# A change to a kernel

A Trainium2 kernel in Tile for eight cores. Each change is traced through the code before it is run; then its result is given, and at the end why.

## The inputs

From the reference program:

~~~python
D_MODEL = 1024
BATCH = 1
SEQ = 1024
DEPTH = 1
DILATED_PATTERNS = ((128, 1), (512, 4), (2048, 16))
N_GROUPS = len(DILATED_PATTERNS)
HEADS_PER_GROUP = 4
N_HEADS_A = N_GROUPS * HEADS_PER_GROUP
HEAD_DIM = 128
QKV_WIDTH = N_HEADS_A * HEAD_DIM
ATTN_OUT = HEADS_PER_GROUP * HEAD_DIM
CONV_DIM = D_MODEL
CONV_WIDTH = 31
D_FF = 2816
FFN_CONV_WIDTH = 3
N_BUCKETS = 32
MAX_DISTANCE = 2048
IN_WIDTH = 3 * QKV_WIDTH + 2 * CONV_DIM + 2 * D_MODEL
RMS_EPS = 1e-6
LN_EPS = 1e-5
NEG_INF = -1e30
kernel_name = "hybrid_dilated_attn_conformer_convffn"
_drawn_inputs = setup_float32
def setup_float32(seed: int = 0) -> dict:
    key = jax.random.key(0)
    ks = jax.random.split(key, 24)
    f32 = jnp.float32
    nrm = lambda k, shape, scale: jax.random.normal(k, shape, f32) * scale
    gain = lambda k, shape: 1.0 + 0.05 * jax.random.normal(k, shape, f32)
    return {
        "x": jax.random.normal(ks[0], (BATCH, SEQ, D_MODEL), f32),
        "w_in": nrm(ks[1], (DEPTH, D_MODEL, IN_WIDTH), D_MODEL ** -0.5),
        "b_gate": nrm(ks[2], (DEPTH, 2 * D_MODEL), 0.02),
        "rel_bias": nrm(ks[3], (N_BUCKETS, N_HEADS_A), 0.5),
        "w_attn_out": nrm(ks[4], (DEPTH, ATTN_OUT, D_MODEL), ATTN_OUT ** -0.5),
        "conv_dw_w": nrm(ks[5], (DEPTH, CONV_WIDTH, CONV_DIM), CONV_WIDTH ** -0.5),
        "conv_dw_b": nrm(ks[6], (DEPTH, CONV_DIM), 0.02),
        "conv_ln_g": gain(ks[7], (DEPTH, CONV_DIM)),
        "conv_ln_b": nrm(ks[8], (DEPTH, CONV_DIM), 0.02),
        "conv_pw_w": nrm(ks[9], (DEPTH, CONV_DIM, D_MODEL), CONV_DIM ** -0.5),
        "w_out": nrm(ks[10], (DEPTH, D_MODEL, D_MODEL), D_MODEL ** -0.5),
        "norm_mix_pre": gain(ks[11], (DEPTH, D_MODEL)),
        "norm_mix_post": gain(ks[12], (DEPTH, D_MODEL)),
        "norm_ffn_pre": gain(ks[13], (DEPTH, D_MODEL)),
        "norm_ffn_post": gain(ks[14], (DEPTH, D_MODEL)),
        "w_up": nrm(ks[15], (DEPTH, D_MODEL, 2 * D_FF), D_MODEL ** -0.5),
        "ffn_conv_w": nrm(ks[16], (DEPTH, FFN_CONV_WIDTH, 2 * D_FF), FFN_CONV_WIDTH ** -0.5),
        "ffn_conv_b": nrm(ks[17], (DEPTH, 2 * D_FF), 0.02),
        "w_down": nrm(ks[18], (DEPTH, D_FF, D_MODEL), D_FF ** -0.5),
    }
def setup_float32(seed=0):
    import zlib
    import numpy as np
    out = dict(_drawn_inputs(seed))
    spreads = {}
    factors = {'b_gate': 8.0, 'conv_ln_b': 3.492, 'ffn_conv_b': 3.476}
    for name, (base, spread) in spreads.items():
        noise = np.random.default_rng([zlib.crc32(name.encode()), seed]).standard_normal(out[name].shape)
        drawn = base * np.exp(spread * noise) if base else spread * noise
        out[name] = __import__('jax').numpy.asarray(drawn.astype(out[name].dtype))
    for name, factor in factors.items():
        out[name] = (out[name] * factor).astype(out[name].dtype)
    return out
def setup_inputs():
    return {k: jnp.asarray(v).astype(jnp.bfloat16) for k, v in setup_float32(0).items()}
~~~

## The kernel

This version passes the check below.

~~~python
from contextlib import ExitStack
import math
import numpy as np
import ml_dtypes
import concourse.bass as bass
import concourse.tile as tile
import concourse.replica_groups as rgs
from concourse import mybir
BF = mybir.dt.bfloat16
F32 = mybir.dt.float32
ACT = mybir.ActivationFunctionType
ALU = mybir.AluOpType
AX = mybir.AxisListType
GROUPS = [list(range(8))]
P = 128
K8 = 8
TK = 130
ARMS = 512
NPE = 13
NDV = 13
NPO = 5
TAGS = {
    "wglu": "xs_b", "crecv": "an", "ohs": "w_ao", "bc": "w_pw0", "tg": "sendC", "xo_h": "cs", "xo_tok": "t1", "g_post": "cs",
    "x1": "recv_c", "mixed": "hoT", "x1t": "sq", "fin": "tz", "h2": "zc", "h2n": "hoT", "nmu2": "rv", "var": "rv",
    "wd0": "w_g0", "wd1": "w_g1", "wd2": "w_g2", "wd3": "w_g3", "wd4": "w_pw0", "wd5": "w_pw1",
    "fu": "th", "accP": "th", "every0": "w_ao", "every1": "w_o0", "ft": "accD", "dg": "pT1", "R": "pe1", "hN": "xs_a", "jk0": "pe0", "jk1": "pe1",
    "wu0": "wu0", "wu1": "hT", "wu2": "xs_b", "wu3": "wk", "wu4": "wv", "wu5": "xs_a", "wu6": "wq", "wu7": "diag",
    "wu8": "wu0", "wu9": "hT", "wu10": "xs_b",
    "ac0": "qT", "ac1": "kT", "ac2": "kv0", "ad0": "vt", "ad1": "pT0", "ad2": "pT1", "ge0": "B", "ge1": "cn", "ge2": "sendC",
}
BUFS = {"sq": 2, "rv": 2}
XN = ("pe0", "pe1", "pT0", "pT1")
XW = 640
def input_shard_spec():
    return {}
def _bucket(d):
    me = 16
    df = np.maximum(d, 1).astype(np.float32)
    large = me + (np.log(df / np.float32(me)) / np.float32(math.log(2048 / me)) * np.float32(16)).astype(np.int32)
    large = np.minimum(large, 31)
    return np.where(d < me, d, large)
def _onehot():
    tab = np.zeros((33, 5 * XW), np.float32)
    for t in range(5):
        for y in range(XW):
            dl = 511 - y
            if t == 0:
                d, r = 2 * dl, 1
            elif t == 1:
                d, r = 2 * dl - 1, 1
            elif t == 2:
                d, r = 2 * dl + 1, 1
            elif t == 3:
                d, r = 2 * dl, 4
            else:
                d, r = 2 * dl, 16
            ok = d >= 0 and d % r == 0 and d // r <= 128
            tab[int(_bucket(np.array([d]))[0]) if ok else 32, t * XW + y] = 1.0
    return tab.astype(ml_dtypes.bfloat16)
def kernel(tc, ins, outs):
    nc = tc.nc
    V, S, T, G, Q = nc.vector, nc.scalar, nc.tensor, nc.gpsimd, nc.sync
    st = ExitStack()
    pid = nc.partition_id()
    par = pid % 2
    oth = (pid + 1) % 2
    slot = pid // 2
    x = ins["x"]
    w_in = ins["w_in"][0]
    out = outs[0][0]
    ident_c = nc.inline_tensor(np.eye(128).astype(ml_dtypes.bfloat16), name="ident_c")
    rev_c = nc.inline_tensor(np.eye(128)[::-1].astype(ml_dtypes.bfloat16), name="rev_c")
    oh_c = nc.inline_tensor(_onehot(), name="oh_c")
    hm = np.ones((8, 128), np.float32)
    hm[0] = 0.0
    hm_c = nc.inline_tensor(hm, name="hm_c")
    dram = st.enter_context(tc.tile_pool(name="dr", bufs=1, space=bass.MemoryType.DRAM))
    sb = st.enter_context(tc.tile_pool(name="sb", bufs=1))
    def mk(shape, dt, name, tag=None, bufs=1):
        return sb.tile(list(shape), dt, name=name, tag=TAGS.get(name, tag or name), bufs=BUFS.get(TAGS[name], 1) if name in TAGS else bufs)
    hT = mk([P, K8, 512], BF, name="hT")
    wq3 = [mk([P, K8, 3, P], BF, name="w" + c) for c in "qkv"]
    diag = mk([P, NPE, P], BF, name="diag")
    cn = mk([P, 30 + 1024], BF, name="cn")
    B = mk([P, 1408], BF, name="B")
    ident = mk([P, P], BF, name="ident")
    rev = mk([P, P], BF, name="rev")
    vecA = mk([P, 8], F32, name="vecA")
    vecB = mk([P, 32], F32, name="vecB")
    ones = mk([P, P], BF, name="ones")
    vecT = mk([P, 232], F32, name="vecT")
    xoT = mk([P, K8, TK], BF, name="xoT")
    hoT = mk([P, K8, TK], BF, name="hoT")
    recv_c = mk([P, K8, TK], BF, name="recv_c")
    recv_a = mk([P, K8, 65], BF, name="recv_a")
    hmask = mk([P, 1], F32, name="hmask")
    V.memset(ones[:], 1.0 / 1024)
    I32 = mybir.dt.int32
    MAGIC = float(0x5F3759DF)
    HS = math.sqrt(0.375)
    def rsqrt(out, v, n, name):
        y = mk([P, n], F32, name="qy" + name, tag="qy" + str(n), bufs=2)
        a = mk([P, n], F32, name="qa" + name, tag="qa" + str(n), bufs=2)
        V.tensor_scalar(out=y[:].bitcast(I32), in0=v.bitcast(I32), scalar1=-0.5, scalar2=MAGIC, op0=ALU.mult, op1=ALU.add)
        V.scalar_tensor_tensor(out=a[:], in0=y[:], scalar=HS, in1=y[:], op0=ALU.mult, op1=ALU.mult)
        V.tensor_tensor(out=a[:], in0=a[:], in1=v, op=ALU.mult)
        V.scalar_tensor_tensor(out=a[:], in0=a[:], scalar=-HS * 10.0 / 3.0, in1=a[:], op0=ALU.add, op1=ALU.mult)
        V.scalar_tensor_tensor(out=out, in0=a[:], scalar=1.875, in1=y[:], op0=ALU.add, op1=ALU.mult)
    st.enter_context(tc.manual_schedule(engines={mybir.EngineType.PE, mybir.EngineType.Activation, mybir.EngineType.DVE, mybir.EngineType.SP}))
    def rows(ap):
        return ap.rearrange("(r c) -> r c", c=P)
    xr = x[0].rearrange("(l two) d -> two l d", two=2)
    xs = mk([P, 4, 1024], BF, name="xs_a")
    wglu = mk([P, K8, 2, 2 * P], BF, name="wglu")
    wv = w_in[:, 0:4608].rearrange("(k p) (s j c) -> j p k s c", p=P, s=9, j=4)
    wg = w_in[:, 4608:6656].rearrange("(k p) (s j c) -> j p k s c", p=P, s=2, j=4)
    vec0 = mk([8, P], BF, name="vec0")
    vec1 = mk([32, P], BF, name="vec1")
    vec2 = mk([128, P], BF, name="vec2")
    vec3 = mk([96, P], BF, name="vec3")
    rbj = mk([33, 3], BF, name="rbj")
    xo_tok = mk([P, 1024], BF, name="xo_tok")
    xo_h = mk([2, 1024], BF, name="xo_h")
    ohs = mk([33, 4 * XW], BF, name="ohs")
    bc = mk([1, 4 * XW], BF, name="bc")
    big = []
    def ld(out, in_, depth=3):
        d = Q.dma_start(out=out, in_=in_)
        if len(big) >= depth:
            tc.add_manual_dep(d.ins, big[-depth].ins.name, mybir.DependencyInfo(mybir.DependencyClass.Sync, mybir.DependencyReason.DATA), reason="bound the load backlog")
        big.append(d)
    S.dma_start(out=ident[:], in_=ident_c[:])
    S.dma_start(out=vec0[:], in_=rows(ins["norm_mix_pre"][0]))
    for n in range(4):
        ld(out=xs[:, n, :], in_=xr[bass.ds(par, 1), n * P:(n + 1) * P, :].rearrange("o l d -> (o l) d"))
    for h in range(4):
        for s in (1, 0):
            ld(out=wglu[:, 2 * h:2 * h + 2, s, :], in_=wg[bass.ds(slot, 1), :, 2 * h:2 * h + 2, s, :].rearrange("o p k c -> (o p) k c"), depth=5)
    glu_last = big[-1]
    for s in (6, 7, 8, 3, 0, 4, 1, 5, 2):
        ld(out=wq3[s // 3][:, :, s % 3, :], in_=wv[bass.ds(slot, 1), :, :, s, :].rearrange("o p k c -> (o p) k c"))
    V.memset(rbj[:], -1e30)
    G.dma_start(out=rbj[0:32, :], in_=ins["rel_bias"].rearrange("b (g j) -> j b g", j=4)[bass.ds(slot, 1), :, :].rearrange("o b g -> (o b) g"), allow_slow_non_contiguous=True)
    gl = G.dma_start(out=rev[:], in_=rev_c[:])
    tc.add_manual_dep(gl.ins, glu_last.ins.name, mybir.DependencyInfo(mybir.DependencyClass.Sync, mybir.DependencyReason.DATA), reason="the GLU weights go first")
    G.dma_start(out=ohs[:, 0:XW], in_=oh_c[:, 0:XW])
    G.dma_start(out=ohs[:, XW:2 * XW], in_=oh_c[:, :].rearrange("b (t y) -> t b y", t=5)[bass.ds(par + 1, 1), :, :].rearrange("o b y -> (o b) y"))
    G.dma_start(out=ohs[:, 2 * XW:4 * XW], in_=oh_c[:, 3 * XW:5 * XW])
    G.dma_start(out=vec1[1:32, :], in_=ins["conv_dw_w"][0].rearrange("t (j c) -> j t c", c=P)[bass.ds(pid, 1), :, :].rearrange("o t c -> (o t) c"))
    G.dma_start(out=vec1[0:1, :], in_=rows(ins["conv_dw_b"][0])[bass.ds(pid, 1), :])
    wz = mk([P, 512], BF, name="wz")
    V.memset(wz[:], 0.0)
    def warm(n, pw_):
        for _ in range(n):
            T.matmul(pw_[:], lhsT=wz[:, 0:P], rhs=wz[:], start=True, stop=True)
    ps_cm = tc.tile_pool(name="ps", bufs=1, space=bass.MemoryType.PSUM)
    ps = ps_cm.__enter__()
    def mm_ps(shape=(P, 512), dt=F32):
        return ps.tile(list(shape), dt, name="mm", tag="mm", bufs=3)
    def tr_ps(shape):
        return ps.tile(list(shape), BF, name="tr", tag="tr", bufs=1)
    tv = mm_ps([P, 8], BF)
    T.transpose(tv[:], vec0[:], ident[0:8, 0:8])
    V.tensor_copy(out=vecA[:], in_=tv[:])
    gpre = vecA[:, 0:8]
    lng = vecT[:, 0:8]
    lnb = vecT[:, 8:16]
    gpost = vecT[:, 16:24]
    bgate = vecT[:, 24:40]
    gffn = vecT[:, 40:48]
    fcw = vecT[:, 48:180]
    fcb = vecT[:, 180:224]
    dww = vecB[:, 1:32]
    dwb = mk([P, 1], F32, name="dwb")
    def vec1_cm():
        tv1 = mm_ps([P, 32], BF)
        T.transpose(tv1[:], vec1[:], ident[0:32, 0:32])
        V.tensor_scalar(out=vecB[:], in0=tv1[:], scalar1=0.5, scalar2=None, op0=ALU.mult)
        V.tensor_copy(out=dwb[:], in_=tv1[:, 0:1])
        for t0, t1_ in ((0, 6), (6, NPE)):
            G.tensor_tensor(out=diag[:, t0:t1_, :], in0=ident[:].unsqueeze(1).to_broadcast([P, t1_ - t0, P]),
                            in1=dww[:, t0:t1_].unsqueeze(2).to_broadcast([P, t1_ - t0, P]), op=ALU.mult)
    scr = dram.tile([1, 4 * XW], BF, name="scr")
    cuts = sorted(set(range(0, 4 * XW, 512)) | set(range(0, 4 * XW, XW)) | {4 * XW})
    bps = {}
    def bias_mm(h):
        bps[h] = ps.tile([P, 1536], F32, name="bps", tag="sp", bufs=1)
        for a, b in zip(cuts, cuts[1:]):
            if (a >= 1536) == (h == 1):
                g = (0, 0, 1, 2)[a // XW]
                T.matmul(bps[h][0:1, a - 1536 * h:b - 1536 * h], lhsT=rbj[:, g:g + 1], rhs=ohs[:, a:b], start=True, stop=True, skip_group_check=True)
    def bias_ev(h):
        a, b = ((0, 1536), (1536, 4 * XW))[h]
        S.copy(out=bc[0:1, a:b], in_=bps[h][0:1, 0:b - a])
    def bias_st():
        S.dma_start(out=scr[:], in_=bc[:])
    def bias_ld():
        for (c, t, tt) in ((0, 0, 1), (256, 1, 1), (512, 2, 2), (896, 3, 3)):
            n = 128 * (tt + 1)
            off = t * XW + 511 - 128 * tt - 127
            a0 = scr[0, off:off + n]
            Q.dma_start(out=B[:, c:c + n], in_=bass.AP(a0.tensor, a0.offset, [[1, P], [1, n]]))
    G.dma_start(out=xo_tok[:], in_=x[0][bass.ds(pid * 128, 128), :])
    G.dma_start(out=xo_h[:], in_=x[0][bass.ds(((pid + 7) % 8) * 128 + 126, 2), :])
    V.memset(vec2[:], 0.0)
    G.dma_start(out=vec2[0:8, :], in_=rows(ins["conv_ln_g"][0]))
    G.dma_start(out=vec2[8:16, :], in_=rows(ins["conv_ln_b"][0]))
    G.dma_start(out=vec2[16:24, :], in_=rows(ins["norm_mix_post"][0]))
    G.dma_start(out=vec2[24:40, :], in_=rows(ins["b_gate"][0]))
    G.dma_start(out=vec2[40:48, :], in_=rows(ins["norm_ffn_pre"][0]))
    fw = ins["ffn_conv_w"][0].flatten().rearrange("(r c) -> r c", c=P)
    G.dma_start(out=vec2[48:128, :], in_=fw[0:80, :])
    G.dma_start(out=vec3[0:52, :], in_=fw[80:132, :])
    G.dma_start(out=vec3[52:96, :], in_=rows(ins["ffn_conv_b"][0]))
    G.dma_start(out=hmask[:], in_=hm_c[:].rearrange("r (p o) -> r p o", o=1)[bass.ds(pid, 1), :, :].rearrange("r p o -> (r p) o"), allow_slow_non_contiguous=True)
    epsT = mk([P, 1], F32, name="epsT")
    V.memset(epsT[:], 1e-6)
    ssx = mk([P, 4], F32, name="ssx")
    rsx = mk([P, 4], F32, name="rsx")
    def sumsq(n, e):
        junk = mk([P, 1024], BF, name="junk", tag=XN[n % 4])
        if e is V:
            V.tensor_tensor_reduce(out=junk[:], in0=xs[:, n, :], in1=xs[:, n, :], op0=ALU.mult, op1=ALU.add, scale=1.0 / 1024, scalar=0.0, accum_out=ssx[:, n:n + 1])
        else:
            S.activation(out=junk[:], in_=xs[:, n, :], func=ACT.Square, scale=1.0 / 32, accum_out=ssx[:, n:n + 1])
    def rstd4():
        S.activation(out=rsx[:], in_=ssx[:], func=ACT.Abs_reciprocal_sqrt, bias=epsT[:])
    PG = {}
    c2 = mk([P, 2, 512], BF, name="c2")
    crecv = mk([P, 512], BF, name="crecv")
    kvr = mk([P, 2, 512], BF, name="kvr")
    cn2 = cn[:, 30:30 + 1024].rearrange("p (l two) -> p two l", two=2)
    tgs = {}
    def glu_ev1(b):
        pv, pg = PG[b]
        tg = tgs[b] = mk([P, 512], BF, name="tg", tag="tg", bufs=2)
        V.tensor_tensor(out=pg[:], in0=pg[:], in1=R[:], op=ALU.mult)
        S.activation(out=tg[:], in_=pg[:], func=ACT.Tanh, scale=0.5)
    def glu_ev2(b):
        pv, pg = PG[b]
        V.scalar_tensor_tensor(out=c2[:, b, :], in0=tgs[b][:], scalar=1.0, in1=pv[:], op0=ALU.add, op1=ALU.mult)
        V.tensor_tensor(out=c2[:, b, :], in0=c2[:, b, :], in1=R[:], op=ALU.mult)
    cc_cm = tc.collective(replica_groups=GROUPS, shared_outs=[crecv[:], kvr[:], recv_c[:], recv_a[:]], sems=4)
    cc = cc_cm.__enter__()
    def pair_send(i, dst, src_of):
        for arm in tc.SwitchCoreId([mybir.EngineType.Pool], n=ARMS):
            rank = arm.logical % 8
            phys = rgs.logical_to_physical_core_id(arm.logical - rank + (rank ^ 1), arm.node_id_4)
            mask = rgs.get_dma_mask_from_physical(arm.pa.phys, phys)
            assert bin(mask).count("1") == 16
            to = rgs.CoreAddress.from_physical(phys)
            cc.remote_dma(dst, src_of(rank % 2), remote_sem=cc.sems[i], pid=to.pnc, routing_id=to.rid, dma_engine_mask=mask)
        cc.wait_inc(cc.sems[i], 16, acquire=[dst])
    def a2a(i, dst, src):
        inc = cc.remote_dma_broadcast_einops(dst, src, remote_sem=cc.sems[i], rearrange="R p S f -> S p R f")
        cc.wait_inc(cc.sems[i], inc, acquire=[dst])
    qT = mk([P, 3, 512], BF, name="qT")
    kT = mk([P, 2, 512], BF, name="kT")
    kv0 = mk([P, 2, 512], BF, name="kv0")
    vt = mk([P, 2, 4, P], BF, name="vt")
    def kproj(g):
        pk = mm_ps()
        for k in range(8):
            T.matmul(pk[:], lhsT=wq3[1][:, k, g, :], rhs=hN[:, k, :], start=(k == 0), stop=(k == 7))
        S.copy(out=kv0[:, 0, :] if g == 0 else kT[:, g - 1, :], in_=pk[:])
    def qproj(g):
        pq = mm_ps()
        for k in range(8):
            T.matmul(pq[:], lhsT=wq3[0][:, k, g, :], rhs=hN[:, k, :], start=(k == 0), stop=(k == 7))
        S.mul(out=qT[:, g, :], in_=pq[:], mul=float(128 ** -0.5))
    def vproj(n):
        pvv = mm_ps()
        for k in range(8):
            T.matmul(pvv[:, 0:384], lhsT=hT[:, k, n * P:(n + 1) * P], rhs=wq3[2][:, k, :, :], start=(k == 0), stop=(k == 7))
        S.activation(out=kv0[:, 1, n * P:(n + 1) * P], in_=pvv[:, 0:128], func=ACT.Copy, scale=rsx[:, n:n + 1])
        S.activation(out=vt[:, :, n, :], in_=pvv[:, 128:384].rearrange("p (g c) -> p g c", g=2), func=ACT.Copy, scale=rsx[:, n:n + 1])
    V.memset(cn[:, 0:30], 0.0)
    pre = mk([P, 1], F32, name="pre")
    S.activation(out=pre[:], in_=epsT[:], func=ACT.Abs_reciprocal_sqrt)
    sumsq(0, S)
    sumsq(1, V)
    sumsq(2, S)
    tpa = ps.tile([P, 6, 512], BF, name="tpa", tag="sp", bufs=1)
    tpb = mm_ps([P, 2, 512], BF)
    tk = [tpb[:, k, :] for k in range(2)] + [tpa[:, k, :] for k in range(6)]
    for n in range(4):
        for k in range(8):
            T.transpose(tk[k][:, n * P:(n + 1) * P], xs[:, n, k * P:(k + 1) * P], ident[:])
    sumsq(3, S)
    rstd4()
    for k in (2, 5):
        S.activation(out=hT[:, k, :], in_=tk[k], func=ACT.Copy, scale=gpre[:, k:k + 1])
    def hev(k):
        V.tensor_scalar(out=hT[:, k, :], in0=tk[k], scalar1=gpre[:, k:k + 1], scalar2=None, op0=ALU.mult)
    for k in (0, 1, 3, 4):
        hev(k)
    dg = mk([P, 4, P], BF, name="dg")
    for n in range(4):
        V.tensor_scalar(out=dg[:, n, :], in0=ident[:], scalar1=rsx[:, n:n + 1], scalar2=1024.0, op0=ALU.mult, op1=ALU.mult)
    for k in (6, 7):
        hev(k)
    R = mk([P, 512], BF, name="R")
    pg0 = ps.tile([P, 512], F32, name="pg", tag="tr", bufs=1)
    pv0 = ps.tile([P, 512], F32, name="pv", tag="po", bufs=1)
    pg1 = mm_ps()
    pv1 = mm_ps()
    PG[0], PG[1] = (pv0, pg0), (pv1, pg1)
    def glu_mm(pp, k, s, b):
        T.matmul(pp[:], lhsT=wglu[:, k, s, b * P:(b + 1) * P], rhs=hT[:, k, :], start=(k == 0), stop=(k == 7))
    for k in range(8):
        glu_mm(pg0, k, 1, 0)
        glu_mm(pv0, k, 0, 0)
        glu_mm(pg1, k, 1, 1)
        if k == 5:
            pR = mm_ps()
            T.matmul(pR[:], lhsT=ones[:], rhs=dg[:].rearrange("p n c -> p (n c)"), start=True, stop=True)
            S.copy(out=R[:], in_=pR[:])
    for k in range(8):
        glu_mm(pv1, k, 0, 1)
    hN = mk([P, K8, 512], BF, name="hN")
    wup = ins["w_up"][0].rearrange("(k p) (s c) -> p k s c", p=P, s=2)
    wdn = ins["w_down"][0].rearrange("(k p) c -> p k c", p=P)
    WU, WD = {}, {}
    def load_up(j, b0, nb):
        w = mk([P, K8, 2, nb * P], BF, name="wu%d" % j)
        for s in range(2):
            for h in range(nb // 2):
                ld(out=w[:, :, s, h * 256:(h + 1) * 256], in_=wup[:, :, s, b0 * P + h * 256:b0 * P + (h + 1) * 256])
        for b in range(nb):
            WU[b0 + b] = (w, b * P)
    def load_down(j):
        nb = min(4, 22 - 4 * j)
        w = mk([P, nb, 1024], BF, name="wd%d" % j)
        for h in range(0, nb, 2):
            ld(out=w[:, h:h + 2, :], in_=wdn[:, 4 * j + h:4 * j + h + 2, :])
        for b in range(nb):
            WD[4 * j + b] = w[:, b, :]
    def tiles(n):
        tl = []
        lo = max(0, n - 1)
        for kk in range(lo, n + 1):
            tl.append((0, 0, kk, 0 + kk - (n - 1), 0))
        for kk in range(lo, n + 1):
            tl.append((0, 1, kk, 2 + kk - (n - 1), 3))
        for kk in range(max(0, n - 2), n + 1):
            tl.append((1, 2, kk, 4 + kk - (n - 2), 1))
        for kk in range(0, n + 1):
            tl.append((2, 3, kk, 7 + kk - (n - 3), 2))
        return tl
    KK = {0: kv0[:, 0, :], 1: kvr[:, 0, :], 2: kT[:, 0, :], 3: kT[:, 1, :]}
    VV = {0: lambda t: kv0[:, 1, t * P:(t + 1) * P], 3: lambda t: kvr[:, 1, t * P:(t + 1) * P],
          1: lambda t: vt[:, 0, t, :], 2: lambda t: vt[:, 1, t, :]}
    SP, PEX, RL, PT, NT = {}, {}, {}, {}, {}
    def scores(n):
        tl = tiles(n)
        sp = ps.tile([P, 1536], F32, name="sp", tag="sp", bufs=1)
        def runs(key):
            r = []
            for i, e in enumerate(tl):
                if r and i % 4 != 0 and key(tl[i - 1], e):
                    r[-1][1] += 1
                else:
                    r.append([i, 1])
            return r
        for i, c in runs(lambda a, b: b[3] == a[3] + 1):
            T.matmul(sp[:, i * P:(i + c) * P], lhsT=rev[:], rhs=B[:, tl[i][3] * P:(tl[i][3] + c) * P],
                     start=(i % 4 == 0), stop=False, skip_group_check=True)
        for i, c in runs(lambda a, b: b[1] == a[1] and b[2] == a[2] + 1):
            g, kr, kk = tl[i][0], tl[i][1], tl[i][2]
            T.matmul(sp[:, i * P:(i + c) * P], lhsT=qT[:, g, n * P:(n + 1) * P], rhs=KK[kr][:, kk * P:(kk + c) * P],
                     start=False, stop=True, skip_group_check=True)
        W = len(tl) * P
        nm = mk([P, 1], F32, name="nm", tag="nm", bufs=2)
        SP[n], NT[n] = sp, nm
        V.tensor_reduce(out=nm[:], in_=sp[:, 0:W], axis=AX.X, op=ALU.max, negate=True)
    def sexp(n):
        sp, nm, W = SP[n], NT[n], len(tiles(n)) * P
        pe = mk([P, 1408], BF, name="pe", tag="pe%d" % (n % 2))
        l = mk([P, 1], F32, name="l", tag="l", bufs=2)
        S.activation(out=pe[:, 0:W], in_=sp[:, 0:W], func=ACT.Exp, bias=nm[:], scale=1.0, accum_out=l[:])
        PEX[n], RL[n] = pe, l
    def pscale(n):
        W = len(tiles(n)) * P
        rl = mk([P, 1], F32, name="rl", tag="rl", bufs=2)
        V.reciprocal(out=rl[:], in_=RL[n][:])
        V.tensor_scalar(out=PEX[n][:, 0:W], in0=PEX[n][:, 0:W], scalar1=rl[:], scalar2=None, op0=ALU.mult)
    def ptr(n):
        nt = len(tiles(n))
        pT = mk([P, 11, P], BF, name="pT", tag="pT%d" % (n % 2))
        PT[n] = pT
        h = (nt + 1) // 2
        for c0, c1, w in ((0, h, 0), (h, nt, 1)):
            tp = tr_ps([P, K8, P]) if w == 0 else mm_ps([P, K8, P], BF)
            for i in range(c0, c1):
                T.transpose(tp[:, i - c0, :], PEX[n][:, i * P:(i + 1) * P], ident[:])
            if w == 0 or n != 1:
                S.copy(out=pT[:, c0:c1, :], in_=tp[:, 0:c1 - c0, :])
            else:
                V.tensor_copy(out=pT[:, c0:c1, :], in_=tp[:, 0:c1 - c0, :])
    def pvm(n):
        tl = tiles(n)
        nt = len(tl)
        po = ps.tile([P, P], F32, name="po", tag="po", bufs=1)
        for i, e in enumerate(tl):
            T.matmul(po[:], lhsT=VV[e[4]](e[2]), rhs=PT[n][:, i, :], start=(i == 0), stop=(i == nt - 1))
        (S.copy if n >= 2 else V.tensor_copy)(out=sendA[:, 2 * n:2 * n + 2, 1:65], in_=po[:].rearrange("p (r i) -> p r i", r=2))
    def conv(h):
        pc = mm_ps()
        for t in range(NPE):
            T.matmul(pc[:], lhsT=diag[:, t, :], rhs=cn[:, h * 512 + t:h * 512 + t + 512], start=(t == 0), stop=(t == NPE - 1))
        return pc
    def conv_ev(h, pc):
        V.scalar_tensor_tensor(out=sendC[:, 4 * h:4 * h + 4, 2:TK], in0=pc[:].rearrange("p (r i) -> p r i", r=4), scalar=dwb[:],
                               in1=accD[:, h * 512:(h + 1) * 512].rearrange("p (r i) -> p r i", r=4), op0=ALU.add, op1=ALU.add)
    def taps(a, b):
        for t in range(a, b):
            src = cn[:, t:t + 1024]
            if t == NPE:
                V.tensor_scalar(out=accD[:], in0=src, scalar1=dww[:, t:t + 1], scalar2=None, op0=ALU.mult)
            else:
                V.scalar_tensor_tensor(out=accD[:], in0=src, scalar=dww[:, t:t + 1], in1=accD[:], op0=ALU.mult, op1=ALU.add)
    ptn = [NPE + NDV]
    def ptap():
        t = ptn[0]
        ptn[0] += 1
        for h in range(2):
            hs = slice(h * 512, h * 512 + 512)
            src = cn[:, t + h * 512:t + h * 512 + 512]
            if t == NPE + NDV:
                S.activation(out=accP[:, hs], in_=src, func=ACT.Copy, scale=dww[:, t:t + 1])
            else:
                tp_ = mk([P, 512], F32, name="tp_", tag=("zc", "tz", "cs", "t1")[2 * (t % 2) + h])
                S.activation(out=tp_[:], in_=src, func=ACT.Copy, scale=dww[:, t:t + 1])
                G.tensor_tensor(out=accP[:, hs], in0=accP[:, hs], in1=tp_[:], op=ALU.add)
    def rstd_cm(pq, eps, name):
        v = mk([P, TK], F32, name="rv" + name, tag="rv", bufs=2)
        V.tensor_scalar(out=v[:], in0=pq, scalar1=eps, scalar2=None, op0=ALU.add)
        r = mk([P, TK], BF, name="rr" + name, tag="rr", bufs=2)
        rsqrt(r[:], v[:], TK, name)
        return r
    def rstd_act(pq, name):
        r = mk([P, TK], BF, name="rr" + name, tag="rr", bufs=2)
        S.activation(out=r[:], in_=pq, func=ACT.Abs_reciprocal_sqrt, bias=epsT[:])
        return r
    def bcast(r):
        return r[:].unsqueeze(1).to_broadcast([P, K8, TK])
    def ownprep1():
        tpo = tr_ps([P, K8, P])
        for k in range(8):
            T.transpose(tpo[:, k, :], xo_tok[:, k * P:(k + 1) * P], ident[:])
        S.copy(out=xoT[:, :, 2:TK], in_=tpo[:])
        tph = mm_ps([P, K8, P], BF)
        for k in range(8):
            T.transpose(tph[:, k, 0:2], xo_h[:, k * P:(k + 1) * P], ident[0:2, 0:2])
        S.activation(out=xoT[:, :, 0:2], in_=tph[:, :, 0:2], func=ACT.Copy, scale=hmask[:])
        sq = mk([P, K8, TK], BF, name="sq", tag="sq", bufs=2)
        S.activation(out=sq[:], in_=xoT[:], func=ACT.Square)
        return sq
    def ownprep1b():
        for k in range(8):
            S.activation(out=hoT[:, k, :], in_=xoT[:, k, :], func=ACT.Copy, scale=gpre[:, k:k + 1])
    def ownprep2(sq):
        pq = mm_ps()
        for k in range(8):
            T.matmul(pq[:, 0:TK], lhsT=ones[:], rhs=sq[:, k, :], start=(k == 0), stop=(k == 7))
        r0 = rstd_cm(pq[:, 0:TK], 1e-6, "0")
        V.tensor_tensor(out=hoT[:], in0=hoT[:], in1=bcast(r0), op=ALU.mult)
    def gate(o0, o1):
        for o in range(o0, o1):
            pg = mm_ps()
            for k in range(8):
                T.matmul(pg[:, 0:TK], lhsT=w_g[o // 4][:, k, (o % 4) * P:(o % 4 + 1) * P], rhs=hoT[:, k, :], start=(k == 0), stop=(k == 7))
            S.activation(out=th[:, o, :], in_=pg[:, 0:TK], func=ACT.Tanh, bias=bgate[:, o:o + 1], scale=0.5)
    def ln1():
        sqc = mk([P, K8, TK], BF, name="sqc", tag="sq", bufs=2)
        S.activation(out=sqc[:], in_=recv_c[:], func=ACT.Square)
        return sqc
    def ln1b(sqc):
        pm = mm_ps()
        for k in range(8):
            T.matmul(pm[:, 0:TK], lhsT=ones[:], rhs=recv_c[:, k, :], start=(k == 0), stop=(k == 7))
        pq2 = mm_ps()
        for k in range(8):
            T.matmul(pq2[:, 0:TK], lhsT=ones[:], rhs=sqc[:, k, :], start=(k == 0), stop=(k == 7))
        S.copy(out=mub[:], in_=pm[:, 0:TK])
        V.tensor_copy(out=mu[:], in_=pm[:, 0:TK])
        nmu2 = mk([P, TK], F32, name="nmu2")
        V.scalar_tensor_tensor(out=nmu2[:], in0=mu[:], scalar=-1.0, in1=mu[:], op0=ALU.mult, op1=ALU.mult)
        var = mk([P, TK], F32, name="var")
        V.scalar_tensor_tensor(out=var[:], in0=pq2[:, 0:TK], scalar=1e-5, in1=nmu2[:], op0=ALU.add, op1=ALU.add)
        lnv.append(var)
    lnv = []
    def lnr1():
        V.tensor_tensor(out=zc[:], in0=recv_c[:], in1=bcast(mub), op=ALU.subtract)
    def lnr2():
        rsqrt(rc[:], lnv[0][:], TK, "c")
    def ln2():
        for hs in (slice(0, 4), slice(4, 8)):
            V.tensor_tensor(out=zc[:, hs, :], in0=zc[:, hs, :], in1=rc[:].unsqueeze(1).to_broadcast([P, 4, TK]), op=ALU.mult)
        for k in (6, 7):
            S.activation(out=zc[:, k, :], in_=zc[:, k, :], func=ACT.Identity, scale=lng[:, k:k + 1], bias=lnb[:, k:k + 1])
        for h in range(2):
            for k in range(4 * h, 4 * h + 4 - 2 * h):
                V.tensor_scalar(out=zc[:, k, :], in0=zc[:, k, :], scalar1=lng[:, k:k + 1], scalar2=lnb[:, k:k + 1], op0=ALU.mult, op1=ALU.add)
            S.activation(out=tz[:, 4 * h:4 * h + 4, :], in_=zc[:, 4 * h:4 * h + 4, :], func=ACT.Tanh)
    def ln3(h):
        hs = slice(4 * h, 4 * h + 4)
        V.scalar_tensor_tensor(out=cs[:, hs, :], in0=tz[:, hs, :], scalar=1.0, in1=zc[:, hs, :], op0=ALU.add, op1=ALU.mult)
    def an_cp():
        V.tensor_copy(out=an[:].rearrange("p s (i two) -> p s two i", two=2), in_=recv_a[:].rearrange("p (s two) i -> p s two i", two=2))
    def pw():
        for b0 in (0, 3, 6):
            b1 = min(8, b0 + 3)
            py = mm_ps((P, 3, TK))
            for h in range(2):
                for o in range(b0, b1):
                    for k in range(4 * h, 4 * h + 4):
                        T.matmul(py[:, o - b0, :], lhsT=w_pw[k // 4][:, k % 4, o * P:(o + 1) * P], rhs=cs[:, k, :],
                                 start=(k == 0 and o == b0), stop=(k == 7), skip_group_check=True)
            if b0 == 3:
                an_cp()
            V.scalar_tensor_tensor(out=t1[:, b0:b1, :], in0=th[:, 8 + b0:8 + b1, :], scalar=1.0, in1=py[:, 0:b1 - b0, :], op0=ALU.add, op1=ALU.mult)
    glu_ev1(0)
    glu_ev1(1)
    glu_ev2(0)
    glu_ev2(1)
    pair_send(0, crecv[:], lambda p: c2[:, 1 - p, :])
    sendA = mk([P, 8, 65], BF, name="sendA")
    sendC = mk([P, 8, TK], BF, name="sendC")
    V.memset(sendA[:, 0, 0:1], 0.0)
    V.memset(sendC[:, 0, 0:2], 0.0)
    S.copy(out=cn2[:, bass.ds(par, 1), :].rearrange("p o l -> p (o l)"), in_=c2[:, bass.ds(par, 1), :].rearrange("p o l -> p (o l)"))
    bias_mm(0)
    bias_ev(0)
    vec1_cm()
    vproj(0)
    for k in range(8):
        V.tensor_tensor(out=hN[:, k, :], in0=hT[:, k, :], in1=R[:], op=ALU.mult)
    vproj(1)
    bias_mm(1)
    bias_ev(1)
    bias_st()
    vproj(2)
    S.copy(out=cn2[:, bass.ds(oth, 1), :].rearrange("p o l -> p (o l)"), in_=crecv[:])
    vproj(3)
    kproj(0)
    w_g = [mk([P, K8, 512], BF, name="w_g%d" % i) for i in range(4)]
    w_pw = [mk([P, 4, 1024], BF, name="w_pw%d" % i) for i in range(2)]
    w_ao = mk([P, 4, 1024], BF, name="w_ao")
    w_o = [mk([P, 4, 1024], BF, name="w_o%d" % i) for i in range(2)]
    wgt = w_in[:, 6656:8704].rearrange("(k p) c -> p k c", p=P)
    for i in range(4):
        for h in range(2):
            ld(out=w_g[i][:, 4 * h:4 * h + 4, :], in_=wgt[:, 4 * h:4 * h + 4, i * 512:(i + 1) * 512])
        if i == 0:
            bias_ld()
    for i in range(2):
        for h in range(2):
            ld(out=w_pw[i][:, 2 * h:2 * h + 2, :], in_=ins["conv_pw_w"][0].rearrange("(k p) c -> p k c", p=P)[:, 4 * i + 2 * h:4 * i + 2 * h + 2, :])
    for h in range(2):
        ld(out=w_ao[:, 2 * h:2 * h + 2, :], in_=ins["w_attn_out"][0].rearrange("(k p) c -> p k c", p=P)[:, 2 * h:2 * h + 2, :])
    for i in range(2):
        for h in range(2):
            ld(out=w_o[i][:, 2 * h:2 * h + 2, :], in_=ins["w_out"][0].rearrange("(k p) c -> p k c", p=P)[:, 4 * i + 2 * h:4 * i + 2 * h + 2, :])
    for j in range(3):
        load_up(j, 2 * j, 2)
    accD = mk([P, 1024], F32, name="accD")
    taps(NPE, NPE + 6)
    pair_send(1, kvr[:], lambda p: kv0[:])
    accP = mk([P, 1024], F32, name="accP")
    ptap()
    qproj(0)
    ptap()
    sq0 = ownprep1()
    mu = mk([P, TK], F32, name="mu")
    mub = mk([P, TK], BF, name="mub")
    rc = mk([P, TK], BF, name="rc")
    kproj(1)
    ptap()
    tvc = tr_ps([P, 224])
    T.transpose(tvc[:, 0:128], vec2[:], ident[:])
    T.transpose(tvc[:, 128:224], vec3[:], ident[0:96, 0:96])
    V.tensor_copy(out=vecT[:, 0:224], in_=tvc[:])
    gffb = mk([P, 8], BF, name="gffb")
    V.tensor_copy(out=gffb[:], in_=tvc[:, 40:48])
    V.tensor_scalar(out=vecT[:, 0:40], in0=vecT[:, 0:40], scalar1=0.5, scalar2=None, op0=ALU.mult)
    qproj(1)
    ownprep1b()
    taps(NPE + 6, NPE + 8)
    ownprep2(sq0)
    kproj(2)
    ptap()
    qproj(2)
    ptap()
    for j in (3, 4):
        load_up(j, 2 * j, 2)
    taps(NPE + 8, NPE + 10)
    scores(0)
    sexp(0)
    pc0 = conv(0)
    taps(NPE + 10, NPE + 12)
    scores(1)
    sexp(1)
    pscale(0)
    taps(NPE + 12, NPE + NDV)
    V.tensor_tensor(out=accD[:], in0=accD[:], in1=accP[:], op=ALU.add)
    th = mk([P, 16, TK], BF, name="th")
    cs = mk([P, K8, TK], BF, name="cs")
    t1 = mk([P, K8, TK], BF, name="t1")
    zc = mk([P, K8, TK], BF, name="zc", tag="zc", bufs=1)
    tz = mk([P, K8, TK], BF, name="tz", tag="tz", bufs=1)
    conv_ev(0, pc0)
    pc1 = conv(1)
    ptr(0)
    conv_ev(1, pc1)
    V.tensor_copy(out=sendC[:, 1:8, 0:2], in_=sendC[:, 0:7, 128:130])
    a2a(2, recv_c[:], sendC[:])
    pscale(1)
    pvm(0)
    gate(0, 2)
    scores(2)
    ptr(1)
    gate(2, 4)
    sexp(2)
    pvm(1)
    gate(4, 6)
    load_down(0)
    sqc = ln1()
    pscale(2)
    scores(3)
    ptr(2)
    gate(6, 7)
    ln1b(sqc)
    sexp(3)
    pvm(2)
    lnr1()
    pscale(3)
    lnr2()
    gate(7, 9)
    ptr(3)
    load_down(1)
    load_up(5, 10, 2)
    gate(9, 11)
    pvm(3)
    S.copy(out=sendA[:, 1:8, 0:1], in_=sendA[:, 0:7, 64:65])
    a2a(3, recv_a[:], sendA[:])
    cc_cm.__exit__(None, None, None)
    ln2()
    gate(11, 14)
    ln3(0)
    ln3(1)
    gate(14, 16)
    S.activation(out=pre[:], in_=epsT[:], func=ACT.Abs_reciprocal_sqrt)
    load_down(2)
    load_up(6, 12, 2)
    load_up(7, 14, 2)
    load_down(3)
    an = mk([P, 4, TK], BF, name="an")
    pw()
    g_post = mk([P, 1024], BF, name="g_post")
    Q.dma_start(out=g_post[:], in_=ins["norm_ffn_post"][0:1, :].to_broadcast([P, 1024]))
    mixed = mk([P, K8, TK], BF, name="mixed")
    t2 = mk([P, K8, TK], BF, name="t2", tag="tz", bufs=1)
    for b0 in (0, 3, 6):
        b1 = min(8, b0 + 3)
        py = mm_ps((P, 3, TK))
        for o in range(b0, b1):
            for k in range(4):
                T.matmul(py[:, o - b0, :], lhsT=w_ao[:, k, o * P:(o + 1) * P], rhs=an[:, k, :], start=(k == 0), stop=(k == 3))
        V.scalar_tensor_tensor(out=t2[:, b0:b1, :], in0=th[:, b0:b1, :], scalar=1.0, in1=py[:, 0:b1 - b0, :], op0=ALU.add, op1=ALU.mult)
        V.tensor_tensor(out=mixed[:, b0:b1, :], in0=t1[:, b0:b1, :], in1=t2[:, b0:b1, :], op=ALU.add)
    ones4 = mk([P, P], BF, name="ones4")
    V.memset(ones4[:], 0.25 / 1024)
    wm = ps.tile([P, 512], F32, name="warm", tag="tr", bufs=1)
    pr = ps.tile([P, 512], F32, name="pr", tag="po", bufs=1)
    po2 = [mm_ps() for b in range(3)]
    sqo = mk([P, K8, TK], BF, name="sqo", tag="sq", bufs=2)
    for b in range(3):
        b0, b1 = 3 * b, min(8, 3 * b + 3)
        for ks in (range(6), range(6, 8)):
            for o in range(b0, b1):
                for k in ks:
                    T.matmul(po2[b][:, (o - b0) * TK:(o - b0 + 1) * TK], lhsT=w_o[k // 4][:, k % 4, o * P:(o + 1) * P], rhs=mixed[:, k, :],
                             start=(k == 0 and o == b0), stop=(k == 7), skip_group_check=True)
        S.activation(out=sqo[:, b0:b1, :], in_=po2[b][:, 0:(b1 - b0) * TK].rearrange("p (o t) -> p o t", t=TK), func=ACT.Square)
        for o in range(b0, b1):
            V.tensor_scalar(out=t1[:, o, :], in0=po2[b][:, (o - b0) * TK:(o - b0 + 1) * TK], scalar1=gpost[:, o:o + 1], scalar2=None, op0=ALU.mult)
        V.tensor_scalar(out=t1[:, b0:b1, 0:2], in0=t1[:, b0:b1, 0:2], scalar1=hmask[:], scalar2=None, op0=ALU.mult)
    for k in range(8):
        T.matmul(pr[:, 0:TK], lhsT=ones4[:], rhs=sqo[:, k, :], start=(k == 0), stop=(k == 7))
    warm(9, wm)
    r1 = rstd_act(pr[:, 0:TK], "1")
    x1 = mk([P, K8, TK], BF, name="x1")
    sq2 = mk([P, K8, TK], BF, name="sq2", tag="sq", bufs=2)
    h2 = mk([P, K8, TK], BF, name="h2", tag="zc", bufs=1)
    HS2 = (slice(0, 4), slice(4, 8))
    rb = r1[:].unsqueeze(1).to_broadcast([P, 4, TK])
    for hs in HS2:
        V.tensor_tensor(out=t1[:, hs, :], in0=t1[:, hs, :], in1=rb, op=ALU.mult)
    for hs in HS2:
        V.tensor_tensor(out=x1[:, hs, :], in0=t1[:, hs, :], in1=xoT[:, hs, :], op=ALU.add)
        S.activation(out=sq2[:, hs, :], in_=x1[:, hs, :], func=ACT.Square)
    for hs in HS2:
        V.tensor_tensor(out=h2[:, hs, :], in0=x1[:, hs, :], in1=gffb[:, hs].unsqueeze(2).to_broadcast([P, 4, TK]), op=ALU.mult)
    RAW = 2
    h2n = mk([P, K8, TK], BF, name="h2n")
    every = [mk([P, 4, 1024], BF, name="every%d" % i) for i in range(2)]
    x1t = mk([P, 1024], BF, name="x1t")
    ps_cm.__exit__(None, None, None)
    ps2 = st.enter_context(tc.tile_pool(name="ps2", bufs=1, space=bass.MemoryType.PSUM))
    py = [ps2.tile([P, 512], F32, name="py%d" % c, tag="big%d" % c, bufs=1) for c in range(2)]
    FA = {}
    R2 = {}
    PU = {}
    def up_mm(i):
        w, co = WU[i]
        if i < 20:
            pu = ps2.tile([P, 2, TK], F32, name="pu", tag="pu", bufs=5)
            PU[i] = [pu[:, 0, :], pu[:, 1, :], pu]
        else:
            PU[i] = [ps2.tile([P, 2, TK], F32, name="pu", tag="pu", bufs=5)[:, 0, :] for s in range(2)]
        for s in range(2):
            for k in range(8):
                T.matmul(PU[i][s], lhsT=w[:, k, s, co:co + P], rhs=(h2 if i < RAW else h2n)[:, k, :], start=(k == 0), stop=(k == 7))
    def up_r2(i):
        V.tensor_tensor(out=PU[i][2][:], in0=PU[i][2][:], in1=R2[0][:].unsqueeze(1).to_broadcast([P, 2, TK]), op=ALU.mult)
    def up_ac(i):
        ac = [mk([P, P], F32, name="a%s%d" % ("cd"[s], i % 3)) for s in range(2)]
        FA[i] = ac
        for s in range(2):
            ch = s * 22 + i
            S.activation(out=ac[s][:], in_=PU[i][s][:, 2:TK], func=ACT.Identity, bias=fcb[:, ch:ch + 1], scale=fcw[:, 88 + ch:89 + ch])
        for s, t in ((0, 1), (1, 1), (0, 0), (1, 0)) if i < 20 else ((0, 1), (0, 0), (1, 1), (1, 0)):
            ch = s * 22 + i
            V.scalar_tensor_tensor(out=ac[s][:], in0=PU[i][s][:, t:t + P], scalar=fcw[:, t * 44 + ch:t * 44 + ch + 1], in1=ac[s][:], op0=ALU.mult, op1=ALU.add)
    def up_blk(i):
        up_mm(i)
        up_ac(i)
    def act_blk(i):
        ac = FA[i]
        ge = mk([P, P], F32, name="ge%d" % (i % 3))
        S.activation(out=ge[:], in_=ac[0][:], func=ACT.Gelu_apprx_tanh)
        f = mk([P, P], BF, name="f", tag="f", bufs=5)
        (G if i < 21 else V).tensor_tensor(out=f[:], in0=ge[:], in1=ac[1][:], op=ALU.mult)
        FA[i] = f
    def down_blk(i):
        for c in range(2):
            T.matmul(py[c][:], lhsT=FA[i][:], rhs=WD[i][:, c * 512:(c + 1) * 512], start=(i == 0), stop=(i == 21))
    LAG = 4
    up_mm(0)
    pr2 = ps2.tile([P, 512], F32, name="pr2", tag="st", bufs=1)
    for k in range(8):
        T.matmul(pr2[:, 0:TK], lhsT=ones[:], rhs=sq2[:, k, :], start=(k == 0), stop=(k == 7))
    R2[0] = rstd_act(pr2[:, 0:TK], "2")
    up_mm(1)
    V.tensor_tensor(out=h2n[:], in0=h2[:], in1=bcast(R2[0]), op=ALU.mult)
    up_r2(0)
    up_r2(1)
    up_ac(0)
    S.activation(out=pre[:], in_=epsT[:], func=ACT.Gelu_apprx_tanh)
    up_ac(1)
    for i in range(22):
        if i >= RAW:
            up_blk(i)
        if i == 6:
            tpx = ps2.tile([P, K8, P], BF, name="tpx", tag="st", bufs=1)
            for k in range(8):
                T.transpose(tpx[:, k, :], x1[:, k, 2:TK], ident[:])
            S.copy(out=x1t[:], in_=tpx[:].rearrange("p k c -> p (k c)"))
        if i >= 1:
            act_blk(i - 1)
        if i >= LAG:
            down_blk(i - LAG)
        if i in (1, 3, 5):
            load_up(8 + i // 2, 16 + (i // 2) * 2, 2)
            if i < 5:
                load_down(4 + i // 2)
    act_blk(21)
    S.activation(out=pre[:], in_=epsT[:], func=ACT.Abs_reciprocal_sqrt)
    sst = mk([P, 1], F32, name="sst")
    ssy = mk([P, 2], F32, name="ssy")
    ft = mk([P, 2, 512], F32, name="ft")
    for i0, i1 in ((22 - LAG, 21), (21, 22)):
        for c in range(2):
            for i in range(i0, i1):
                T.matmul(py[c][:], lhsT=FA[i][:], rhs=WD[i][:, c * 512:(c + 1) * 512], start=False, stop=(i == 21))
    for c in range(2):
        jk = mk([P, 512], BF, name="jk%d" % c)
        S.activation(out=jk[:], in_=py[c][:], func=ACT.Square, scale=1.0 / 32, accum_out=ssy[:, c:c + 1])
        V.tensor_tensor(out=ft[:, c, :], in0=py[c][:], in1=g_post[:, c * 512:(c + 1) * 512], op=ALU.mult)
        if c == 0:
            V.tensor_scalar(out=sst[:], in0=ssy[:, 0:1], scalar1=1e-6, scalar2=None, op0=ALU.add)
    ry = mk([P, 1], F32, name="ry")
    S.activation(out=ry[:], in_=ssy[:, 1:2], func=ACT.Abs_reciprocal_sqrt, bias=sst[:])
    fin = mk([P, 1024], BF, name="fin")
    fu = mk([P, 512], BF, name="fu")
    S.activation(out=fu[:], in_=ft[:, 1, :], func=ACT.Copy, scale=ry[:])
    V.scalar_tensor_tensor(out=fin[:, 0:512], in0=ft[:, 0, :], scalar=ry[:], in1=x1t[:, 0:512], op0=ALU.mult, op1=ALU.add)
    V.tensor_tensor(out=fin[:, 512:1024], in0=fu[:], in1=x1t[:, 512:1024], op=ALU.add)
    POOL, SPE = mybir.EngineType.Pool, mybir.EngineType.SP
    orow = out.rearrange("(r p) f -> p r f", p=P)
    with tc.collective(replica_groups=GROUPS, shared_outs=[every[0][:], every[1][:]], sems=7) as cc:
        for arm in tc.SwitchCoreId([POOL, SPE], n=ARMS):
            node = arm.node_id_4
            rank = arm.logical % 8
            base = arm.logical - rank
            phys = [rgs.logical_to_physical_core_id(base + r, node) for r in range(8)]
            mask = [rgs.get_dma_mask_from_physical(phys[r], phys[0]) for r in range(8)]
            if rank != 0:
                to = rgs.CoreAddress.from_physical(phys[0])
                cc.remote_dma(every[rank // 4][:, rank % 4, :], fin[:], remote_sem=cc.sems[rank - 1], pid=to.pnc, routing_id=to.rid, dma_engine_mask=mask[rank])
            else:
                cc.wait_entry_barrier(synchronizes=[every[0][:], every[1][:]])
                Q.dma_start(out=orow[:, 0, :], in_=fin[:])
                for r in (1, 2, 4, 5, 6, 3, 7):
                    e = every[r // 4][:, r % 4, :]
                    cc.wait_inc(cc.sems[r - 1], bin(mask[r]).count("1"), acquire=[e])
                    Q.dma_start(out=orow[:, r, :], in_=e)
    st.close()
~~~

## The check

Each version is built for the chip and then run in the instruction-level simulator with its race detector on. The run must end, and the outputs must be finite and agree with the reference within bounds. A version can fail by a data race, a semaphore race, a deadlock, NaN or inf, wrong values, a read of memory that it has not written, or a refusal by the build. The simulator fills memory that was never written with NaN and refuses most reads of bytes that still belong to an earlier tile. Tile gives a tile its slot at its first write; tiles of one tag take their slots in the order in which the code first writes them, while other ready work may be reordered; a deadlock over slots is found when the kernel is built.

## Change 1, to the kernel above

~~~diff
--- before.py
+++ after.py
@@ -19,6 +19,7 @@
 NPE = 13
 NDV = 13
 NPO = 5
+NE = 5
 TAGS = {
     "wglu": "xs_b", "crecv": "an", "ohs": "w_ao", "bc": "w_pw0", "tg": "sendC", "xo_h": "cs", "xo_tok": "t1", "g_post": "cs",
     "x1": "recv_c", "mixed": "hoT", "x1t": "sq", "fin": "tz", "h2": "zc", "h2n": "hoT", "nmu2": "rv", "var": "rv",
@@ -419,6 +420,16 @@
                 V.tensor_scalar(out=accD[:], in0=src, scalar1=dww[:, t:t + 1], scalar2=None, op0=ALU.mult)
             else:
                 V.scalar_tensor_tensor(out=accD[:], in0=src, scalar=dww[:, t:t + 1], in1=accD[:], op0=ALU.mult, op1=ALU.add)
+    def par_view(ap, q):
+        return ap.rearrange("p (m two) -> p two m", two=2)[:, bass.ds(q, 1), :].rearrange("p o m -> p (o m)")
+    def half_taps(a, b, mine):
+        for t in range(a, b):
+            q = par if mine == (t % 2 == 0) else oth
+            o, src = par_view(accD[:], q), par_view(cn[:, t:t + 1024], q)
+            if mine and t <= NPE + 1:
+                V.tensor_scalar(out=o, in0=src, scalar1=dww[:, t:t + 1], scalar2=None, op0=ALU.mult)
+            else:
+                V.scalar_tensor_tensor(out=o, in0=src, scalar=dww[:, t:t + 1], in1=o, op0=ALU.mult, op1=ALU.add)
     ptn = [NPE + NDV]
     def ptap():
         t = ptn[0]
@@ -536,6 +547,8 @@
     vproj(0)
     for k in range(8):
         V.tensor_tensor(out=hN[:, k, :], in0=hT[:, k, :], in1=R[:], op=ALU.mult)
+    accD = mk([P, 1024], F32, name="accD")
+    half_taps(NPE, NPE + NE, True)
     vproj(1)
     bias_mm(1)
     bias_ev(1)
@@ -564,8 +577,8 @@
             ld(out=w_o[i][:, 2 * h:2 * h + 2, :], in_=ins["w_out"][0].rearrange("(k p) c -> p k c", p=P)[:, 4 * i + 2 * h:4 * i + 2 * h + 2, :])
     for j in range(3):
         load_up(j, 2 * j, 2)
-    accD = mk([P, 1024], F32, name="accD")
-    taps(NPE, NPE + 6)
+    half_taps(NPE, NPE + NE, False)
+    taps(NPE + NE, NPE + 6)
     pair_send(1, kvr[:], lambda p: kv0[:])
     accP = mk([P, 1024], F32, name="accP")
     ptap()
@@ -628,14 +641,14 @@
     sqc = ln1()
     pscale(2)
     scores(3)
+    ln1b(sqc)
     ptr(2)
     gate(6, 7)
-    ln1b(sqc)
     sexp(3)
     pvm(2)
     lnr1()
+    lnr2()
     pscale(3)
-    lnr2()
     gate(7, 9)
     ptr(3)
     load_down(1)
~~~

### Trace

1. The diff, hunk by hunk.
 - `NE = 5`: a new constant.
 - `par_view` and `half_taps`: new helpers. They read `cn` and `accD` through a register-held parity and use `dww`, on the Vector engine.
 - `accD = mk(...)` and `half_taps(13, 18, True)` move between the `hN` products and `vproj(1)`. Tag `accD`, [128, 1024] fp32.
 - The later `accD` creation and `taps(13, 19)` become `half_taps(13, 18, False)` and `taps(18, 19)`.
 - `ln1b(sqc)` moves before `ptr(2)`, which changes the order of PSUM tag `mm`. `lnr2()` moves before `pscale(3)` and touches `var` and `rc`.

2. Does the early half read only data already in `cn`? `cn2 = cn[:, 30:30 + 1024]` is split by `two`, so row l of parity q sits at column 30+2l+q, which has column parity q. The own half is written by `S.copy(out=cn2[:, bass.ds(par, 1), :]...)`, ahead of the new call in the code; columns 0 to 29 are zeroed by `V.memset(cn[:, 0:30], 0.0)`. Output column 2m+q at tap t reads column 2m+q+t.
 - `mine` True, t=13: `True == False`, so q=oth, and column parity (oth+13)%2 = par. Own data.
 - t=14: q=par, column parity par. t=17: q=oth, column parity par.
 - The highest column is 17+1023=1040, inside 1054.
 
 So no early tap touches the `crecv` half.

3. Is every half of `accD` initialised once, and each tap counted once? In the early call, t=13 assigns the oth half and t=14 the par half, both with `tensor_scalar` because `t <= NPE + 1`. Then t=15 adds to oth, t=16 to par, t=17 to oth. In the late call, t=13 has `False == False`, so q=par; t=14 gives oth, 15 par, 16 oth, 17 par, all additions because `mine` is False. Each of the five taps therefore reaches both halves. `taps(18, 19)` handles t=18, and its `t == NPE` branch is not taken, so nothing is reset. The later calls begin at 19, 21, 23 and 25, ending at 26. The sum of 13 taps is complete, differing only in fp32 addition order.

4. Does the late half see the partner's rows? `S.copy(out=cn2[:, bass.ds(oth, 1), :]..., in_=crecv[:])` stands after `vproj(2)`, before the late call, and is ordered by Tile as a write followed by a read. The late call at t=13 with q=par reads column parity oth, which is that copy's data.

5. Can the partner copy race the early reads? The real columns have opposite parity, so no byte at column 30 or above is shared. If the dependency tracker treats the register offset as covering both parities, the Scalar copy merely waits for the Vector reads. Those reads need only the own copy, `dww` and the padding, all earlier, so that extra wait cannot form a cycle.

6. Is `dww` ready? `vec1_cm()` writes `vecB` before `vproj(0)`, and the new call comes after. `accD` shares its tag only with `ft`, first written at the end. Its first write moves earlier but meets no other tile in that slot, and no byte is added to the pool.

7. Are the operands legal? Input is bf16 with step 2 in SBUF; output and `in1` are fp32 with step 2; the scalar is an fp32 [P, 1] column. bf16 starts are at multiples of 2 bytes and fp32 starts at multiples of 4, as the Trainium skill's SBUF page requires. All SBUF inputs start at partition 0, so the different-quadrant hazard does not arise. In-place use names the same addresses for `in1` and `out`; consecutive updates of one half are read-after-write on the Vector engine, which Tile orders by semaphore. The rearrangement `"p o m -> p (o m)"` over a `bass.ds(..., 1)` dimension has the form of the `cn2` copies on Scalar. The register value is now needed on the Vector queue too; `pid % 2` is a Bass expression, and the Trainium skill's PSUM page describes `tensor_copy` on that engine with a register-held offset. Nothing printed limits the id to other engines, though no earlier line exercises it there.

8. Does moving `ln1b` jam the `mm` slots? The tag has 3 buffers. Allocation order around it becomes gate 4, gate 5, `pm`, `pq2`, the second tile of `ptr(2)`, gate 6, gate 7. `pm` replaces gate 3, `pq2` gate 4, the `ptr(2)` tile gate 5; all three evacuate by Tanh on Scalar earlier in its queue. Gate 6 replaces `pm`, read by `S.copy(out=mub...)` and `V.tensor_copy(out=mu...)`; gate 7 replaces `pq2`, read by the `var` instruction.
 - Tensor queue: scores 3, `pm`, `pq2`, `ptr(2)`, gate 6.
 - Scalar queue: Tanh 4, Tanh 5, Square into `sqc`, `mub`, the two `ptr(2)` copies, Tanh 6, exp 3.
 - Vector queue: `pscale(2)`, the max for scores 3, `mu`, `nmu2`, `var`.
 
 `scores(3)` needs the `sp` slot, freed by `sexp(2)`, earlier on Scalar. `ptr(2)` needs `pscale(2)`, earlier on Vector. Every arrow points back in the code.

9. Can waiting earlier on `recv_c` hang across cores? `pm` and the Square both need `a2a(2, ...)`, whose sends depend on `sendC`, complete before `gate(0, 2)`. The Square already stood ahead of `ptr(2)` in the Scalar queue. No core withholds its `a2a(2)` send behind `ln1b`, so the wait ends.

10. Does moving `lnr2` alter its operands? `var` is made in `ln1b`, before `lnr1`; tag `rv` has two buffers, `nmu2` and `var` follow `rv0`, and nothing takes a slot between. `rc` is first read by `ln2`. `pscale(3)` needs only exp 3 on Scalar, whose `nm` comes earlier from Vector. The `mub` and `mu` reads of one bank are on two engines, and Tile serialises such a same-bank pair of two engines within one tile.

11. Forecast. No step found a fault. The riskiest new access is the early parity read of `cn` with half of `accD` unwritten; the line `q = par if mine == (t % 2 == 0) else oth` keeps it on own data, and `t <= NPE + 1` initialises both halves. Remaining doubt lies in register-held offsets on the Vector queue. A pass is expected.

Verdict before the run: it passes the check (chance of passing: 85 in 100).

### Result

The version passed the check.

## Why change 1 passed

A near version read memory that it had not written, or went out of bounds:

~~~text
concourse.bass_interp.WorkerFailure: Worker process crashed during simulation: 1 (exit code 1), 2 (exit code 1), 3 (exit code 1), 4 (exit code 1), 5 (exit code 1), 6 (exit code 1), 7 (exit code 1), 8 (exit code 1)
Worker 1 raised RuntimeError: Attempt to read data for sbuf tensor accD_866 (id: 59) accessed memory that's uninitialized
(The other workers' errors are in this exception's `raised`, and on stderr.)
~~~

From that version to this one:

~~~diff
--- before.py
+++ after.py
@@ -427,5 +427,5 @@
             q = par if mine == (t % 2 == 0) else oth
             o, src = par_view(accD[:], q), par_view(cn[:, t:t + 1024], q)
-            if t == NPE:
+            if mine and t <= NPE + 1:
                 V.tensor_scalar(out=o, in0=src, scalar1=dww[:, t:t + 1], scalar2=None, op0=ALU.mult)
             else:
~~~

The change splits the first five Vector taps by column parity, so that own-parity data of `cn` is used before the partner's half arrives. The easiest place to break is the first write of `accD`. One own tap fills only one half: at t=13, `par if mine == (t % 2 == 0) else oth` gives `oth`; at t=14 it gives `par`. The assignment must therefore happen twice, once per half.

`if mine and t <= NPE + 1:` does that: t=13 and t=14 of the early call both use `tensor_scalar`, which does not read `accD`. Every later trip accumulates onto a written half.

The near version had `if t == NPE:`. There t=14 of the early call takes the `scalar_tensor_tensor` branch and reads, as `in1=o`, the `par` half that nothing has written. The message names this: `accD_866` "accessed memory that's uninitialized". Past that point (not run), t=13 of the late call, on q=par, would assign again and discard the t=14 and t=16 sums.

The rule is the checker's, that a Vector instruction such as this `scalar_tensor_tensor` may not read unwritten memory; the code's parity arithmetic decides the case.

The trace in hindsight. Step 3 decided it: it ran t=13 to 17 in both calls and showed both halves assigned once and accumulated after. Step 2's parity holds when recounted: (oth+13)%2 = par, and 17+1023=1040 is inside 1054. Step 8's slot order recounts with three `mm` buffers. Step 7 rested partly on a guess, "Nothing printed limits the id to other engines"; the pass settles that the build and simulator accept the register offset on the Vector queue, and says nothing of the chip. The pass also settles step 5's doubt over the partner copy and the moved `ln1b` and `lnr2`, as far as the simulator goes.

To carry over. When an accumulation is split into strided halves, run the first trips by hand and check that each half has its own initialising write before its first accumulate, and that no later trip assigns again.
